# A change to a kernel

A Trainium2 kernel in raw Bass. Each change is traced through the code before it is run; then its result is given, and at the end why.

## The inputs

From the reference program:

~~~python
D_MODEL = 1024
BATCH = 1
SEQ = 512
DEPTH = 1
CHUNK = 64
EPS = 1e-6
ATT_HEADS = 16
ATT_KV_HEADS = 2
HEAD_DIM = 64
ATT_GROUP = ATT_HEADS // ATT_KV_HEADS
ATT_WIDTH = ATT_HEADS * HEAD_DIM
KV_WIDTH = ATT_KV_HEADS * HEAD_DIM
WINDOW = 128
WINDOW_CHUNKS = WINDOW // CHUNK
KEY_BLOCK = (WINDOW_CHUNKS + 1) * CHUNK
ROPE_DIM = HEAD_DIM // 4
ROPE_THETA = 500000.0
SG_BLOCK = 128
SG_GROUPS = 8
SG_WIDTH = 1024
SG_GROUP_WIDTH = SG_WIDTH // SG_GROUPS
N_BRANCHES = 2
IN_SIZES = [ATT_WIDTH, KV_WIDTH, KV_WIDTH, ATT_WIDTH,
            SG_WIDTH, SG_WIDTH, SG_WIDTH,
            N_BRANCHES * D_MODEL]
IN_WIDTH = int(sum(IN_SIZES))
IN_SPLITS = [int(s) for s in np.cumsum(IN_SIZES)[:-1]]
N_META = 16
D_MIX = D_MODEL
D_POOL = D_MIX // 4
POOL_WINDOWS = (2, 4, 8, 16)
POOL_GROUPS = len(POOL_WINDOWS)
POOL_GW = D_POOL // POOL_GROUPS
D_CONV = D_MIX // 4
CONV_K = 31
D_RNN = D_MIX - D_POOL - D_CONV
RG_HEADS = 8
RG_HD = D_RNN // RG_HEADS
RG_CONV_K = 4
RG_C = 8.0
def setup_inputs(seed=0):
    out = dict(first_inputs(seed))
    for name, value in second_inputs(seed + 1).items():
        if name != "x":
            out[name + "_2"] = value
    return out
def setup_inputs(seed=0):
    import zlib
    import numpy as np
    out = dict(_drawn_inputs(seed))
    spreads = {}
    factors = {'b_merge': 23.925,
     'att_sinks': 48.332,
     'sg_ln_g': 8.0,
     'sg_ln_b': 40.453,
     'convb_dw_b_2': 5.869,
     'convb_ln_g_2': 3.67,
     'convb_ln_b_2': 8.0,
     'rg_b_a_2': 62.499,
     'rg_b_x_2': 42.084,
     'sg_b': 3.02}
    for name, (base, spread) in spreads.items():
        noise = np.random.default_rng([zlib.crc32(name.encode()), seed]).standard_normal(out[name].shape)
        drawn = base * np.exp(spread * noise) if base else spread * noise
        out[name] = __import__('jax').numpy.asarray(drawn.astype(out[name].dtype))
    for name, factor in factors.items():
        out[name] = (out[name] * factor).astype(out[name].dtype)
    return out
~~~

## The kernel

This version passes the check below. Parts that the changes do not touch are left out, as marked.

~~~python
import concourse.bass as bass
from concourse import mybir
from contextlib import ExitStack
F32 = mybir.dt.float32
R32 = mybir.dt.float32r
ALU = mybir.AluOpType
ACT = mybir.ActivationFunctionType
AX = mybir.AxisListType
D = 1024
S = 512
# ... lines 11 to 17 stand in the diff
    def restart(self):
        self.count = dict.fromkeys(self.count, 0)
    def kind(self, name):
        return next(("all" + k for k in KINDS if name.endswith(k)), name)
    def done(self, name, key=None, by=1):
        kind = self.kind(name)
        if kind not in self.sems:
            self.sems[kind] = self.new_sem("s_" + kind)
        self.count[kind] = self.count.get(kind, 0) + by
        self.value[name, key] = self.count[kind]
        return self.sems[kind], by
class Waits:
    def __init__(self, engine, book):
        self.engine, self.book, self.passed = engine, book, {}
    def wait_ge(self, name, key=None):
        kind = self.book.kind(name)
        value = self.book.value[name, key] if key is not None else self.book.count[kind]
        if self.passed.get(kind, 0) < value:
            self.passed[kind] = value
            self.engine.wait_ge(self.book.sems[kind], value)
class CountOnly:
# ... lines 39 to 41 left out
    scalar_tensor_tensor = tensor_copy = memset = reciprocal = bn_stats = bn_aggr = tensor_reduce = nothing
    stream_shuffle = tensor_tensor_scan = dma_start = nothing
class NoWaits:
    def wait_ge(self, name, key=None):
        pass
def weight_blocks():
    blocks, tiles = [], []
    def cols(nm, r0, c0, n, kk=8, per=2):
        for c in range(n):
            tiles.extend((len(blocks), i) for i in range(per))
            blocks.append((nm, r0, c0 + 1024 // kk * per * c, kk, per))
# ... lines 53 to 89 left out
P11, P_7, P12, P_5, P_6, P_3, P_4 = range(7)
def build(nc, t):
    with ExitStack() as ctx:
# ... lines 93 to 101 left out
        P = sb("P", [128, 2048])
# ... lines 103 to 108 left out
        sm = sb("sm", [128, 224])
        with ExitStack() as first:
# ... lines 111 to 113 left out
            F3f = first.enter_context(nc.sbuf_tensor("F3", [128, 4096], F32))[:]
            raw = first.enter_context(nc.sbuf_tensor("raw", [128, 2, 8, 256], F32))
        X = sb("X", [128, 8, 512])
# ... lines 117 to 121 left out
        ps = ctx.enter_context(nc.psum_tensor("ps", [128, 8, 512], F32))
# ... lines 123 to 135 left out
        rw = sm[:, 208:224].rearrange("p (c k) -> p c k", c=4)
        xn = F1f.rearrange("p (t c) -> p t c", t=4)
        rows = [F3f[:, 128 * i:128 * i + 128] for i in range(3)]
# ... lines 139 to 142 left out
        sinkb, rr = sm[:, 0:16], sm[:, 20:24]
# ... lines 144 to 146 left out
        out_v = t["out"][0].rearrange("(t p) c -> p t c", p=128)
# ... lines 148 to 153 left out
        v_pieces = [(0, Vt[:], (slice(0, 4), slice(0, 2))), (64, Mv, (slice(0, 2), slice(0, 2))),
# ... lines 155 to 162 left out
        sinks4 = sm[:, 64:80].rearrange("p (j b t) -> p j b t", j=4, b=2)
# ... lines 164 to 167 left out
        def at_small(i):
# ... lines 169 to 171 left out
            ng, rs, rd = [sm[:, c + 4 * n:c + 4 * n + 4].rearrange("p (b t) -> p b t", b=2) for n in range(3)]
# ... lines 173 to 175 left out
        mv = sm[:, 112:120].rearrange("p (t s) -> p t s", t=4)
# ... lines 177 to 191 left out
        gf2 = sm[:, 196:204]
        dk = [sm[:, 150 + 4 * i:154 + 4 * i] for i in range(6)]
        c8n, c8p = dk[4], dk[5]
        v1, rc = sm[:, 130:138], sm[:, 138:146]
        mu, va, m2 = sm[:, 184:188], sm[:, 188:192], sm[:, 192:196]
# ... lines 197 to 210 left out
        p_on, p_r = sm[:, 104:105], (sm[:, 105:106], sm[:, 106:107])
# ... lines 212 to 215 left out
        tmpf = tmp[:].rearrange("p i n -> p (i n)")
        ones_r, sums_h, sums_l = Ah[:, 4096:4224], x_part[:, 0:512], x_part[:, 512:1024]
        Z = X[:].rearrange("p k n -> p (k n)").rearrange("p (t c) -> p t c", t=4)
        Y = F1f.rearrange("p (r c t n) -> p r c t n", r=2, c=2, t=2)
        Hl_flat = Hl[:].rearrange("p k n -> p (k n)")
        by4 = lambda ap: ap.rearrange("p (k n) -> p k n", k=4)
        by2 = lambda ap: ap.rearrange("p (k n) -> p k n", k=2)
        x_parts = [tuple(by4(a[:, c:c + 1024]) for c in (o, o + 1024))
                   for a, o in ((Hl_flat, 0), (Hl_flat, 2048), (x_part, 0))]
        x_sum = by4(tmpf[:, 2048:3072])
        x_sum7 = by4(x_sum_7[:])
        quarters = {(0, 0): F2f[:, 0:2048], (1, 0): F2f[:, 2048:4096], (0, 1): w12_w22[:, 0:2048],
                    (1, 1): tmpf[:, 0:2048]}
        w_sum3 = [by2(P[:, 1024:2048]), by2(w12_w22[:, 2048:3072])]
        acc = [by2(F4f[:, 1024 * i:1024 * i + 1024]) for i in range(4)]
        acc_of = {P11: 0, P_7: 1, P_5: 2, P_6: 3}
        kept = {P11: acc[3], P_7: acc[1], P12: by2(x_sum_7[:]), P_5: by2(P[:, 1024:2048])}
# ... lines 233 to 239 stand in the diff
            _, _, _, kk, per = blocks[blk]
            return raw[:, blk % 2].rearrange("p k n -> p (k n)")[:, 0:1024 * per].rearrange("p (k n) -> p k n", k=kk)
        def quarter(q, r, h):
            return by2(quarters[q, r][:, 1024 * h:1024 * h + 1024])
        def raw_tile(j):
            blk, i = tiles[j]
            if blk is None:
                _, n, h = i
                if n == P_7:
                    return w_sum3[h]
                return quarter(*{P11: (0, 0), P12: (1, 0), P_3: (1, 1)}.get(n, (0, 1)), h)
            n = 1024 // blocks[blk][3]
            return raw_block(blk)[:, :, n * i:n * i + n]
        def tile_rows(j):
            return 2 if tiles[j][0] is None else blocks[tiles[j][0]][3]
        def in_w_last(j):
            return tiles[j][0] is None and tiles[j][1][:2] == (3, P_3)
        def turn_of(j):
            m = j - J_UP - 8
            return m - 2 if j >= down_tile(3, P_4, 0) else m
# ... lines 260 to 272 left out
        def w_sum_name(n, h):
            return f"w_sum7{h}" if n == P_7 else f"w_sum{h}"
        def low_ready(j):
            return ("w_low" if tiles[j][0] is None else "lo"), j
        def last_tile(blk):
            return max(j for j in range(n_tiles) if tiles[j][0] == blk)
        def pair_banks(j):
            return (0, 1) if (j - J_IN2) % 2 == 0 else (2, 3)
        def up_tile(part, n):
            return J_UP + 22 * part + n
        def down_tile(part, n, h):
            return J_UP + 22 * part + 8 + 2 * n + h
        def up_bank(part, n):
            if part == 0 and n < 2:
                return 4 + n
            return 2 * ((9 * part + n // 2) % 2) + n % 2
        def down_bank(part, n, r):
# ... lines 290 to 295 stand in the diff
            return {P11: x_half(0, 0), P_7: x_sum7, P12: x_half(0, 1), P_4: x_half(1, 1)}.get(n, x_sum)
        def x_slot(part, n):
            return x_parts[(7 * part + n) % 3]
        def y_half(rows, cols):
            return Y[:, rows, cols]
        def y_row(r, c0, n):
            return Y[:, r // 2, c0 // 512, r % 2, c0 % 512:c0 % 512 + n]
        def slot(u):
            return tmp[:, u % 7, 0:512]
        U_Q, U_ZA, U_PV, U_GATE, U_GS, U_SGO, U_META = 2, 10, 18, 34, 42, 50, 58
        def slot_free(u):
            u -= 7
            if u < U_Q:
                return ("k_low", 1) if u == 0 else ("v_turned", 0)
            if U_GATE <= u < U_GS:
                n = u - U_GATE
                return "drained", J_GATE + 4 * (n // 2) + 2 + n % 2
# ... lines 313 to 316 left out
        def sync_program(e, w):
            def load_block(blk):
                nm, r0, c0, kk, per = blocks[blk]
                src = t[nm][0][r0:r0 + 128 * kk, c0:c0 + 1024 // kk * per].rearrange("(k p) n -> p k n", p=128)
# ... lines 321 to 323 left out
            def load_first(h):
                nm, r0, c0, _, _ = blocks[0]
                src = t[nm][0][r0 + 512 * h:r0 + 512 * h + 512, c0:c0 + 256].rearrange("(k p) n -> p k n", p=128)
                e.dma_start(raw_block(0)[:, 4 * h:4 * h + 4], src).then_inc(*b.done(f"first_in{h}", 0, 16))
            for n, (k0, k1) in enumerate(((0, 2), (2, 4), (4, 8))):
                c = slice(128 * k0, 128 * k1)
# ... lines 330 to 342 left out
            for nm in ("final_g", "mix_norm_g_2", "mlp_norm_g_2", "final_norm_g_2", "b_merge", None, "pool_scale_2",
# ... lines 344 to 350 left out
                e.dma_start(rows[1][at_row:at_row + n], src.rearrange("(k p) -> k p", p=128)).then_inc(
                    *b.done("vec_in", at_row, 16))
                at_row += n
            for c in range(4):
                e.dma_start(rows[1][88 + 4 * c:92 + 4 * c], t["rg_conv_w_2"][0][:, 128 * c:128 * c + 128]).then_inc(
                    *b.done("vec_in", ("rw", c), 16))
            for c in range(2):
                e.dma_start(rows[2][31 * c:31 * c + 31], t["convb_dw_w_2"][0][:, 128 * c:128 * c + 128]).then_inc(
# ... lines 359 to 399 left out
            for part in range(4):
# ... lines 401 to 410 left out
                else:
                    w.wait_ge(*low_ready(down_tile(part - 1, P11, 0)))
                    w.wait_ge(*low_ready(down_tile(part - 1, P11, 1)))
                    load_quarter(part, 0, 0)
                    w.wait_ge(*low_ready(down_tile(part - 1, P_7, 0)))
                    w.wait_ge(*low_ready(down_tile(part - 1, P_7, 1)))
                    load_7(part)
                    w.wait_ge(*low_ready(down_tile(part - 1, P12, 0)))
                    w.wait_ge(*low_ready(down_tile(part - 1, P12, 1)))
                    w.wait_ge("w_sum_v", (part - 1, P_4, 1))
                    load_quarter(part, 1, 0)
                    w.wait_ge(*low_ready(down_tile(part - 1, P_3, 0)))
                    w.wait_ge(*low_ready(down_tile(part - 1, P_3, 1)))
                    load_quarter(part, 1, 1)
                    w.wait_ge(*low_ready(down_tile(part - 1, P_4, 1)))
                    load_quarter(part, 0, 1)
                load_block(up + 2)
                load_block(up + 3)
                if part == 0:
                    w.wait_ge("mlp_mean", 0)
# ... lines 431 to 440 stand in the diff
                w.wait_ge("hi", j)
                kk = blocks[tiles[j][0]][3]
                ks = list(ks)
                order = []
                for part in (ks[:len(ks) - tail], ks[len(ks) - tail:]):
                    order += [(k, w_hi, x) for k in part for x in (xh, xl)] + [(k, w_lo, xh) for k in part]
                for g, banks in enumerate(groups):
                    for ev in free[g:g + 1]:
                        w.wait_ge(*ev)
                    for n, (k, of, x) in enumerate(order):
                        if (g, n) in between:
                            between[g, n]()
                        w.wait_ge(*x_ready(k))
                        if of is w_lo:
                            w.wait_ge("lo", j)
                        for bk, c0, c1 in banks:
                            mm = e.matmul(ps[:, bk, 0:c1 - c0], of(j)[:, k % kk, 128 * g:128 * g + 128], x[:, k, c0:c1],
# ... lines 458 to 488 left out
            def spread(bank, name):
                c = {"row": 0, "mix": 8, "row2": 16, "mean": 24, "dev": 32}[name]
# ... lines 491 to 503 left out
            e.transpose(ps[:, 3, 0:8], rows[0][0:8], ident[0:8, 0:8]).then_inc(*b.done("gn_turned", 0))
# ... lines 505 to 533 left out
            for j in range(J_Q, J_ZA):
# ... lines 535 to 541 left out
                if j == 6:
                    w.wait_ge("vec_in", ("cw", 1))
                    w.wait_ge("rotated", 2)
                    e.transpose(ps[:, 6, 0:104], rows[1][0:104], ident[0:104, 0:104])
                    e.transpose(ps[:, 6, 128:190], rows[2][0:62], ident[0:62, 0:62]).then_inc(*b.done("vec_turned", 0))
# ... lines 547 to 551 left out
            e.matmul(ps[:, 7, 128:144], ones[0:16, :], sm[0:16, 26:42], start=True, stop=True).then_inc(
# ... lines 553 to 573 left out
            def probs_turn(i):
                p, u = i // 4, i % 2
                pieces = [(1, 0), (0, 0)] if p == 0 else [(0, 0), (1, 1), (0, 1), (1, 0)]
                whole = 1 if p == 0 else 2
# ... lines 578 to 583 left out
                for n, (h, k) in enumerate(pieces):
                    for part in range(2):
                        mm = e.transpose(ps4[:, 6 if n < whole else 7, part, h], Pf[:, u, part, h, 128 * k:128 * k + 128],
# ... lines 587 to 630 left out
            def sg_mix(i, h):
# ... lines 632 to 636 left out
                for g in range(4 * h, 4 * h + 4):
                    c = slice(128 * g, 128 * g + 128)
# ... lines 639 to 713 left out
            def conv_spreads():
                w.wait_ge("x1_kept", 2)
                spread(4, "mean")
# ... lines 717 to 785 left out
            def down(part, n):
                xh, xl = x_slot(part, n)
                kept = n in (P_3, P_4)
# ... lines 789 to 792 left out
                for h, low, r in turns:
# ... lines 794 to 796 left out
                    fresh = not (kept and part)
                    if h == 0 and low == 0 and fresh:
                        w.wait_ge(*down_free(part, n, r))
                    for k, x in ([(k, xh) for k in ks] if low else [(k, x) for x in (xh, xl) for k in ks]):
                        if x is xl:
                            w.wait_ge("a_low", (part, n))
# ... lines 803 to 807 left out
                        mm = e.matmul(ps[:, down_bank(part, n, r), :], x[:, k, 128 * r:128 * r + 128], of(j)[:, k % 2],
                                      start=(first and fresh), stop=(last and not (kept and part < 3)))
                    if low and (h or r):
                        mm.then_inc(*b.done("products", (j, r)))
            def down_free(part, n, r):
                if n == P_4:
# ... lines 814 to 818 left out
                last = {P12: P11, P_5: P_7, P_6: P12}[n]
                return ("kept", (last, r)) if part == 3 else ("down_out", (part, last, r))
            for part in range(4):
                for n in range(8):
# ... lines 823 to 825 left out
                    else:
                        free = (("down_out", (part - 1, P_5 if n < 2 else P_6, n % 2)) if n < 4 else
# ... lines 828 to 837 left out
            xh, xl = x_slot(3, P_4)
            w.wait_ge("a_low", (3, P_4))
            order = [(k, w_hi, x) for k in range(4) for x in (xh, xl)] + [(k, w_lo, xh) for k in range(4)]
            for r, c0, c1, bk in ((0, 0, 512, 6), (1, 0, 256, 7), (1, 256, 512, down_bank(3, P_5, 0))):
                if bk < 4:
                    w.wait_ge("kept", (P_5, 0))
                for m, (k, of, x) in enumerate(order):
                    j = down_tile(3, P_4, k // 2)
# ... lines 846 to 848 left out
                    mm = e.matmul(ps[:, bk, 0:c1 - c0], x[:, k, 128 * r:128 * r + 128], of(j)[:, k % 2, c0:c1],
                                  start=(m == 0 and bk < 4), stop=(m == 11))
                mm.then_inc(*b.done("last_products", (2 + r, c0 // 256)))
        def scalar_program(e, w):
            def copy(out, src, scale=1.0):
                return e.activation(out, src, ACT.Copy, scale=scale)
            def cast(j):
# ... lines 856 to 858 left out
                else:
                    part, n, h = i
                    if n in (P11, P12, P_3):
                        w.wait_ge(f"quarter{int(n != P11)}{int(n == P_3)}_in", part)
                    else:
                        by_dve = n == P_4 or (n, h) == (P_6, 1)
# ... lines 865 to 874 left out
                copy(w_hi(j), raw_tile(j)).then_inc(*b.done("hi", j))
            def x_high(k):
                w.wait_ge("gn_set", 0)
                w.wait_ge("x_turned", k)
                copy(Hh[:, k], ps[:, 4 + k % 4, :], g_n[:, k:k + 1]).then_inc(*b.done("x_high", k))
            def first_high(i):
                w.wait_ge("first_in1", 0)
                copy(whi[:, i, 4:8], raw_block(0)[:, 4:8, 128 * i:128 * i + 128]).then_inc(*b.done("hi", i))
            def identity(key):
                copy(id_r, ident[:]).then_inc(*b.done("id_set", key))
            def table(fn):
                e.activation(sm[:, 107:108], ones[:, 0:1], fn)
            e.dma_start(ident[:], t["c_ident"]).then_inc(*b.done("ident_in", 0, 16))
            e.dma_start(rows[0][0:8], t["norm_g"][0].rearrange("(k p) -> k p", p=128)).then_inc(*b.done("gn_in", 0, 16))
            w.wait_ge("ones_set", 0)
            e.activation(sm[:, 25:26], ones[:, 0:1], ACT.Sqrt)
# ... lines 891 to 898 left out
            e.activation(rr, rr, ACT.Sqrt).then_inc(*b.done("row_factor", 0))
            def q_high(k):
                j, e2 = k // 2, k % 2
                w.wait_ge("rotated", k + 1)
                for part in range(2):
                    o, y = 64 * part, q_at(part)[:, j, :, e2]
                    src = slot(U_Q + k)[o:o + 64].rearrange("p (n c) -> p n c", n=8)
                    copy(y[o:o + 64], src).then_inc(*b.done("q_high", (k, part)))
            def v_copies(n):
                o, dst, tg = v_pieces[n]
                w.wait_ge("v_low", 0)
                for i, d in enumerate((0, 64)):
                    copy(dst[d:d + 64], f(vv[o:o + 64])[:, *tg]).then_inc(*b.done("v_copied", 2 * n + i))
            def k_high(g):
                o, x = 64 * g, 64 - 64 * g
                w.wait_ge("rotated", 0)
                copy(kdh[o:o + 64, g], slot(0)[o:o + 64]).then_inc(*b.done("k_high", g))
                w.wait_ge("k_high", g)
                copy(kdh[x:x + 64, g], f(kdh[o:o + 64, g])).then_inc(*b.done("k_copied", (g, "high")))
                w.wait_ge("k_low", g)
                copy(kdl[x:x + 64, g], f(kdl[o:o + 64, g])).then_inc(*b.done("k_copied", g))
# ... lines 920 to 939 left out
            mss = sm[0:16, 24:25]
# ... lines 941 to 943 left out
            e.activation(mss, mss, ACT.Sqrt).then_inc(*b.done("meta_factor", 0))
# ... lines 945 to 953 left out
            def exps(i):
# ... lines 955 to 960 left out
                for part in range(2):
                    for h in range(2):
                        c0, _, W = span_of(p, h)
                        e.activation(Pf[:, u, part, h, c0:c0 + W], s_b[:, part, h, 0:W], ACT.Exp, bias=ng[:, part, h:h + 1],
                                     scale=0.125, accum_out=rs[:, part, h:h + 1])
                e.activation(es, es, ACT.Exp).then_inc(*b.done("exps", i))
            def probs_high(i):
# ... lines 968 to 970 left out
                if i < 4:
                    copy(pth4[:, 0, :, 1], ps4[:, 6, :, 1]).then_inc(*b.done("probs_high", (i, 0)))
                    copy(pth4[:, 1, :, 0], ps4[:, 7, :, 0]).then_inc(*b.done("probs_high", (i, 1)))
                else:
                    copy(pth[:, 0], ps[:, 6, :]).then_inc(*b.done("probs_high", (i, 0)))
                    copy(pth[:, 1], ps[:, 7, :]).then_inc(*b.done("probs_high", (i, 1)))
            def half_moved(i):
                w.wait_ge("values", i)
                w.wait_ge(*slot_free(U_PV + i))
                copy(slot(U_PV + i)[0:64], ps[64:128, 3, :]).then_inc(*b.done("half_moved", i))
# ... lines 981 to 992 left out
            def att_high(n):
                w.wait_ge("att_out", 15)
                copy(A8h[:, n], F2[:, n]).then_inc(*b.done("att_high", n))
            def sg_values(h):
                w.wait_ge("row_factor", 0)
                for r, bk in enumerate(((4, 1, 2, 0), (5, 6, 7, 3))[h]):
                    w.wait_ge("products", (J_V + 4 * h + 3, r))
                    e.activation(vt[:, r, 512 * h:512 * h + 512], ps[:, bk, :], ACT.Gelu,
                                 scale=rr[:, r:r + 1]).then_inc(*b.done("sg_v", (h, r)))
# ... lines 1002 to 1019 left out
            e.activation(mv[:, :, 1], mv[:, :, 1], ACT.Sqrt).then_inc(*b.done("sg_factor", 0))
# ... lines 1021 to 1024 left out
            def vn_high(i):
# ... lines 1026 to 1028 left out
                copy(vnh, vn).then_inc(*b.done("vn_high", i))
# ... lines 1030 to 1051 left out
            for n in range(8):
                cast(60 + n)
                if n == 2:
                    w.wait_ge("small_in", "all")
                    w.wait_ge("sg_products", (3, 1))
                    copy(sh, smallw).then_inc(*b.done("small_high", 0))
# ... lines 1058 to 1063 left out
                copy(A8h[:, n], F4[:, n]).then_inc(*b.done("sg_high", n))
            def x_again(k):
                w.wait_ge("x_again_turned", k)
                w.wait_ge("sg_low", k)
                copy(F4[:, k], ps[:, 4 + k % 2, :]).then_inc(*b.done("x_again_set", k))
# ... lines 1069 to 1071 left out
            for n in range(8):
# ... lines 1073 to 1077 left out
                copy(Hh[:, n], F1[:, n]).then_inc(*b.done("y_high", n))
# ... lines 1079 to 1081 left out
            copy(AMh[:, :, 0:16], tm).then_inc(*b.done("meta_high", 0))
# ... lines 1083 to 1089 left out
            def side(c, k):
# ... lines 1091 to 1096 left out
                copy(dst, ub[:, c, k:k + 512], cw[:, c, k:k + 1]).then_inc(*b.done("side", (c, k)))
            def conv_start(c):
                w.wait_ge("drained", VALUE2[c])
                w.wait_ge(*(("rescaled", 3) if c else ("r2_rows", 0)))
                e.activation(ps[:, 6 + c, :], ub[:, c, 0:512], ACT.Identity, scale=cw[:, c, 0:1],
# ... lines 1102 to 1105 left out
            def xc_first(c):
                w.wait_ge("drained", CX2[c])
                e.activation(xc[:, c], cxp[:, c, 0:SM], ACT.Identity, scale=rw[:, c, 0:1],
                             bias=rc_b[:, c:c + 1]).then_inc(*b.done("xc_first", c))
            def xc_high(c):
                w.wait_ge("xc_set", c)
                copy(gin[c][0], xc[:, c]).then_inc(*b.done("xc_high", c))
# ... lines 1113 to 1119 left out
            def decays(c0):
                w.wait_ge("decay", 0)
                for c in (c0, c0 + 1):
# ... lines 1123 to 1125 left out
                    e.activation(w_set[c % 2][2], w_set[c % 2][0], ACT.Tanh, scale=c8p[:, c:c + 1]).then_inc(
                        *b.done("rec_tanh", c))
                for c in (c0, c0 + 1):
                    w.wait_ge("rec_tanh", c)
                    e.activation(w_set[c % 2][0], w_set[c % 2][0], ACT.Exp, scale=c8n[:, c:c + 1]).then_inc(
                        *b.done("rec_decay", c))
                for c in (c0, c0 + 1):
# ... lines 1133 to 1135 left out
            def roots(c0):
                for c in (c0, c0 + 1):
                    w.wait_ge("rec_factor", c)
                    e.activation(w_set[c % 2][2], w_set[c % 2][2], ACT.Sqrt).then_inc(*b.done("rec_root", c))
            def pool_high(c):
                w.wait_ge("pool_mixed", c)
                copy(Hh[:, c], pl[:, c, 16:SM]).then_inc(*b.done("pool_high", c))
            def pool_out(c):
                w.wait_ge("pool_products", c)
                copy(Hh[:, c], ps[:, 4 + c, :], psc[:, c:c + 1]).then_inc(*b.done("pool_out_high", c))
# ... lines 1146 to 1148 left out
            def cg_high(c):
                w.wait_ge("cg_times", c)
                copy(Hh[:, 4 + c], at_cg(c)).then_inc(*b.done("cg_high", c))
            def x1_keep(m):
                w.wait_ge("products", (J_OUT2 + 1 + m // 2, m % 2))
                w.wait_ge("rec_root", m)
                copy(cxp[:, m, 0:512], ps[:, X1_BANKS[m], :]).then_inc(*b.done("x1_kept", m))
            cast(84)
            w.wait_ge("means", 0)
            e.activation(rc, rc, ACT.Sqrt).then_inc(*b.done("row_factors", 0))
# ... lines 1159 to 1163 left out
            copy(R1s, ps[:, 7, :]).then_inc(*b.done("r1_set", 0))
# ... lines 1165 to 1244 left out
            e.activation(va, va, ACT.Sqrt).then_inc(*b.done("conv_dev", 0))
            for c in range(2):
                w.wait_ge("conv_normed", c)
                e.activation(cv[:, c], cv[:, c], ACT.Silu, scale=cl_g[:, c:c + 1], bias=cl_b[:, c:c + 1]).then_inc(
                    *b.done("conv_silu", c))
            for c in range(2):
                w.wait_ge("conv_silu", c)
                copy(Hh[:, 2 + c], cv[:, c]).then_inc(*b.done("conv_in_high", c))
            cast(103)
            w.wait_ge("conv_products", 1)
            for m in range(2):
                copy(Hh[:, 2 + m], ps[:, 4 + m, :]).then_inc(*b.done("conv_high", m))
            def u3_high(m):
                w.wait_ge("x1_late", m)
                w.wait_ge("products", (J_OUT2 - 1, 0))
                copy(A8h[:, m], F3[:, m], g_u[:, m:m + 1]).then_inc(*b.done("u3_high", m))
# ... lines 1261 to 1273 left out
            def residual(n):
# ... lines 1275 to 1277 left out
                copy(Y[:, :, n // 4, :, 128 * (n % 4):128 * (n % 4) + 128], src).then_inc(*b.done("residual_set", n))
            def a_high(part, n):
                if n in (P11, P12, P_4):
                    w.wait_ge("act_set", (part, 3 if n == P11 else 7))
                else:
                    w.wait_ge("x_sum", (part, n))
# ... lines 1284 to 1288 left out
                copy(x_slot(part, n)[0], x_operand(n)).then_inc(*b.done("a_high", (part, n)))
            cast(106)
            w.wait_ge("products", (J_UP - 1, 3))
            copy(ones_r, ones[:]).then_inc(*b.done("mlp_ones", 0))
# ... lines 1293 to 1298 left out
            copy(sums_h, sq[2]).then_inc(*b.done("mlp_sums_high", 0))
            cast(108)
            w.wait_ge("mlp_inverse", 0)
            e.activation(RB, RB, ACT.Sqrt).then_inc(*b.done("mlp_factor", 0))
# ... lines 1303 to 1305 left out
            def keep(n):
                for r in range(2):
                    bank = ps[:, down_bank(3, n, r), :]
                    w.wait_ge("products", (down_tile(3, n, 1), r))
                    w.wait_ge("vector_step", "spread")
                    if n in less:
                        copy(less[n][:, r], bank, -1.0).then_inc(*b.done("less", (n, r)))
                    copy(kept[n][:, r], bank).then_inc(*b.done("kept", (n, r)))
# ... lines 1314 to 1329 left out
            for part in range(4):
# ... lines 1331 to 1341 left out
                for i in range(14):
                    j = down_tile(part, 0, 0) + i + 4
                    if i == 6:
                        if part == 3:
                            keep(P12)
                        a_high(part, P_3)
                    if i == 8:
                        if part == 3:
                            keep(P_5)
                        a_high(part, P_4)
                    if j < n_tiles and not in_w_last(j):
                        cast(j)
                    if i in (0, 2, 3):
                        a_high(part, {0: P12, 2: P_5, 3: P_6}[i])
                    if part == 3 and i in (2, 3):
                        keep(P11 if i == 2 else P_7)
            def square(r, c0, n, o, total):
                return e.activation(F2f[:, o:o + n], y_row(r, c0, n), ACT.Square, accum_out=total)
            def last_square(r, i, c0, n):
                w.wait_ge("last_added", (r, i))
                total = R3[:, 0:1] if i else ssq[:, 2 * r + 1:2 * r + 2]
                square(r, c0, n, 2048 + 512 * r + c0 % 512, total).then_inc(*b.done("last_square", (r, i)))
            def factor(rows):
# ... lines 1365 to 1374 stand in the diff
                w.wait_ge("y11_in", P12)
                first_square(r)
            for r in range(2):
                last_square(r, 0, 512, 512)
# ... lines 1379 to 1395 stand in the diff
            def low(out, src, high):
                return e.tensor_tensor(out, src, f(high), ALU.subtract)
            def scaled(out, bk, R, j):
                e.tensor_tensor(out, ps[:, bk, :], R, ALU.mult).then_inc(*b.done("drained", j))
            e.memset(rows[1], 0.0).then_inc(*b.done("rows_zero", 0))
            e.memset(ones[:], 1.0).then_inc(*b.done("ones_set", 0))
            w.wait_ge("gn_turned", 0)
            e.tensor_copy(g_n, ps[:, 3, 0:8]).then_inc(*b.done("gn_set", 0))
            w.wait_ge("first_in0", 0)
            for i in (1, 0):
                e.tensor_copy(whi[:, i, 0:4], raw_block(0)[:, 0:4, 128 * i:128 * i + 128]).then_inc(
                    *b.done("first_hi_v", i))
            def x_low(k):
                w.wait_ge("gn_set", 0)
                w.wait_ge("x_high", k)
                e.scalar_tensor_tensor(Hl[:, k], ps[:, 4 + k % 4, :], g_n[:, k:k + 1], f(Hh[:, k]), ALU.mult,
                                       ALU.subtract).then_inc(*b.done("x_low", k))
# ... lines 1413 to 1431 left out
            e.reciprocal(rr, rr).then_inc(*b.done("mean_inverse", 0))
# ... lines 1433 to 1491 left out
            e.tensor_copy(sm[:, 208:224], ps[:, 6, 88:104])
# ... lines 1493 to 1499 left out
            mss, md = sm[0:16, 24:25], sm[0:16, 26:42]
# ... lines 1501 to 1503 left out
            e.reciprocal(mss, mss).then_inc(*b.done("meta_inverse", 0))
# ... lines 1505 to 1509 left out
            e.tensor_copy(sm[:, 42:58], ps[:, 7, 128:144]).then_inc(*b.done("meta_set", 0))
# ... lines 1511 to 1539 left out
            def values(i):
                p, j = i // 4, i % 4
                w.wait_ge("half_moved", i)
                for part in (1, 0):
                    o, x = 64 * part, slice(256 * part, 256 * part + 256)
# ... lines 1545 to 1564 left out
            def softmax(i):
# ... lines 1566 to 1569 left out
                e.reciprocal(rd, den).then_inc(*b.done("softmax", i))
# ... lines 1571 to 1601 left out
            e.reciprocal(mv[:, :, 1], mv[:, :, 1]).then_inc(*b.done("sg_inverse", 0))
# ... lines 1603 to 1632 left out
            def mixed(i, h):
                cut = slice(512 * h, 512 * h + 512)
# ... lines 1635 to 1647 left out
            for h in range(2):
                o, c0 = 64 * h, 64 * h
                e.tensor_copy(wt[o:o + 64, :, 0, c0:], w4[o:o + 64, :, c0:]).then_inc(*step())
                w.wait_ge("vector_step")
                low(wt[o:o + 64, :, 1, c0:], w4[o:o + 64, :, c0:], wt[o:o + 64, :, 0, c0:]).then_inc(
# ... lines 1653 to 1686 left out
            def decay():
# ... lines 1688 to 1694 left out
                e.reciprocal(a[2], a[2]).then_inc(*step())
# ... lines 1696 to 1756 left out
            for o, constants_ in ((0, (0.0, 0.5, 0.125)), (64, (1.0, 0.25, 0.0625))):
                for i, value in enumerate(constants_):
                    e.memset(sm[o:o + 64, 104 + i:105 + i], value).then_inc(*b.done("pool_factors", (o, i)))
# ... lines 1760 to 1764 left out
            e.reciprocal(rc[:, 0:4], v1[:, 0:4]).then_inc(*step())
# ... lines 1766 to 1770 left out
            e.reciprocal(v1[:, 4:8], v1[:, 4:8]).then_inc(*step())
# ... lines 1772 to 1778 left out
            e.tensor_copy(Rb[:, 0:16], sm[:, 42:58]).then_inc(*b.done("r2_set", 0))
# ... lines 1780 to 1958 left out
            e.reciprocal(va, va).then_inc(*b.done("conv_inverse", 0))
            spread_parts("mean", 24, mu)
            w.wait_ge("conv_dev", 0)
            spread_parts("dev", 32, va)
            w.wait_ge("spread", "mean")
# ... lines 1964 to 2008 left out
            e.reciprocal(RB, RB).then_inc(*b.done("mlp_inverse", 0))
            def act(part, n):
                j = up_tile(part, n)
                if n == 0:
                    w.wait_ge(*(("a_low", (part - 1, P_4)) if part else ("products", (J_UP - 1, 3))))
# ... lines 2014 to 2017 left out
            def x_sums(part, n):
                one, other, old = {P_7: (x_half(1, 0), x_half(0, 0), None), P_5: (x_half(1, 0), x_half(1, 1), None),
                                   P_6: (x_half(0, 0), x_sum, P_5), P_3: (x_half(0, 1), x_sum, P_6)}[n]
                w.wait_ge("act_set", (part, 3 if n == P_7 else 7))
                if old is not None:
                    w.wait_ge("a_low", (part, old))
                elif part:
                    w.wait_ge("a_low", (part - 1, P_3))
                e.tensor_tensor(x_operand(n), one, other, ALU.subtract).then_inc(*b.done("x_sum", (part, n)))
            def a_low(part, n):
                w.wait_ge("a_high", (part, n))
                low(x_slot(part, n)[1], x_operand(n), x_slot(part, n)[0]).then_inc(*b.done("a_low", (part, n)))
            def w_sum(part, n, h):
                q, r, old = (1, 1, P_5) if n == P_6 else (1, 0, P_6)
# ... lines 2032 to 2042 left out
            def out(part, n):
                for r in range(2):
                    bank = ps[:, down_bank(part, n, r), :]
                    y = y_half(0, 0)[:, r] if n == P12 else acc[acc_of[n]][:, r]
                    w.wait_ge("products", (down_tile(part, n, 1), r))
                    signal = b.done("down_out", (part, n, r))
                    if n != P12 and part == 0:
# ... lines 2050 to 2053 left out
            def last_sum():
                w.wait_ge("y11_in", P11)
                w.wait_ge("shared_in", P_5)
                for r in range(2):
                    w.wait_ge("products", (down_tile(3, P_6, 1), r))
                    e.tensor_tensor(acc[3][:, r], ps[:, down_bank(3, P_6, r), :], less[P11][:, r], ALU.add).then_inc(
                        *b.done("down_out", (3, P_6, r)))
# ... lines 2061 to 2064 left out
            for part in range(4):
                for n in range(8):
                    act(part, n)
                    if part == 3 and n < 6:
                        w.wait_ge("down_out", (2, P_6, 1))
# ... lines 2070 to 2075 left out
                    if n == 4:
                        a_low(part, P11)
                    if n == 5:
                        a_low(part, P_7)
# ... lines 2080 to 2082 left out
                x_sums(part, P_5)
                w_low(part, 4)
                a_low(part, P12)
# ... lines 2086 to 2089 left out
                a_low(part, P_5)
                x_sums(part, P_6)
# ... lines 2092 to 2094 left out
                w_sum(part, P_6, 1)
                a_low(part, P_6)
                w_low(part, 8)
                if part < 3:
                    out(part, P12)
                x_sums(part, P_3)
                if part < 3:
                    w_sum(part, P_4, 0)
                    a_low(part, P_3)
                    w_low(part, 9)
                    w_sum(part, P_4, 1)
# ... lines 2106 to 2108 left out
                    a_low(part, P_4)
                    w_low(part, 13)
                    out(part, P_5)
                    out(part, P_6)
                else:
                    w_low(part, 9)
                    w_sum(part, P_4, 0)
                    w_sum(part, P_4, 1)
                    a_low(part, P_3)
                    w_low(part, 12)
                    a_low(part, P_4)
                    w_low(part, 13)
                    last_sum()
            by_row = ssq.rearrange("p (r s) -> p r s", s=2)
            def last_add(r, i, bk, c0, n):
                y = y_row(r, c0, n)
                w.wait_ge(*(("products", (down_tile(3, P_3, 1), r)) if r < 2 else ("last_products", (r, i))))
                e.tensor_tensor(y, ps[:, bk, 0:n], y, ALU.add).then_inc(*b.done("last_added", (r, i)))
            def first_means(r):
                w.wait_ge("first_square", r)
                w.wait_ge("first_square", r + 1)
                e.tensor_scalar(v4[:, r:r + 2], by_row[:, r:r + 2, 0], 1.0 / D, EPS, ALU.mult, ALU.add).then_inc(
                    *b.done("first_means", r))
            def last_mean(rows, total, i=0):
                so_far, mean = v4[:, rows], v4[:, 4 + rows.start:4 + rows.stop]
                last = rows.start < 3 or i == 1
                for r in range(rows.start, rows.stop):
                    w.wait_ge("last_square", (r, i))
                w.wait_ge(*(("vector_step",) if i else ("first_means", rows.start // 2 * 2)))
                e.scalar_tensor_tensor(mean if last else so_far, total, 1.0 / D, so_far, ALU.mult, ALU.add).then_inc(
                    *step())
# ... lines 2140 to 2158 stand in the diff
            w.wait_ge("a_low", (3, P_4))
            last_add(0, 0, down_bank(3, P_3, 0), 512, 512)
            times_g(0)
# ... lines 2162 to 2181 stand in the diff
                for part in range(2 * h, 2 * h + 2):
                    k = slice(2 * part, 2 * part + 2)
                    ins = e.tensor_tensor(wlo[:, i, k], raw_block(0)[:, k, 128 * i:128 * i + 128], f(whi[:, i, k]),
                                          ALU.subtract)
                    ins.then_inc(*b.done("lo", ("first", i, part)))
                if h:
                    b.value["lo", i] = b.count["lo"]
            def low(j):
                kk = tile_rows(j)
                n = 1024 // kk
                if low_ready(j)[0] != "lo":
                    return
                w.wait_ge("hi", j)
                for part in range(4):
                    cut = ((slice(part * kk // 4, (part + 1) * kk // 4), slice(None)) if kk >= 4
                           else (slice(None), slice(part * n // 4, (part + 1) * n // 4)))
                    ins = e.tensor_tensor(w_lo(j)[:, *cut], raw_tile(j)[:, *cut], f(w_hi(j))[:, *cut], ALU.subtract)
# ... lines 2199 to 2222 left out
            def w_sum(part, n, h):
                q, r = {P_7: (1, 1), P_5: (0, 0), P_6: (1, 1)}[n]
                if n == P_7:
                    w.wait_ge("quarter7_in", (part, 1))
                elif n == P_5:
                    w.wait_ge("quarter01_in", part)
                else:
                    w.wait_ge(*low_ready(down_tile(part, P_5, h)))
                r0, c0 = 1024 * part + 512 * q + 256 * h, 512 * r
                src = t["w_down_2"][0][r0:r0 + 256, c0:c0 + 512].rearrange("(k p) n -> p k n", p=128)
# ... lines 2233 to 2276 left out
            for part in range(4):
# ... lines 2278 to 2281 left out
                w_sum(part, P_5, 0)
                low(up_tile(part, 7))
                w_sum(part, P_5, 1)
                w_sum(part, P_6, 0)
                if part < 3:
                    lows(up_tile(part + 1, 0), up_tile(part + 1, 5))
            def add_to(name, y, src, n, after=None):
                if after is not None:
                    w.wait_ge(name, after)
                if n != P_6:
                    w.wait_ge("kept", (n, 1))
                e.dma_start(y, src, accum_op=ALU.add).then_inc(*b.done(name, n, 16))
            w.wait_ge("vector_step", "spread")
            add_to("y11_in", y_half(0, 0), kept[P11], P11)
            add_to("y22_in", y_half(1, 1), kept[P_7], P_7)
            w.wait_ge("less", (P_7, 1))
            add_to("y21_in", y_half(1, 0), less[P_7], P_7)
            add_to("y11_in", y_half(0, 0), kept[P12], P12, P11)
# ... lines 2300 to 2321 stand in the diff
        gpsimd_program(CountOnly(), NoWaits())
        tensor_program(CountOnly(), NoWaits())
        b.restart()
        block = ctx.enter_context(nc.Block())
        @block.sync
        def _(e):
            sync_program(e, Waits(e, b))
        @block.scalar
        def _(e):
            scalar_program(e, Waits(e, b))
        @block.vector
        def _(e):
            vector_program(e, Waits(e, b))
        @block.gpsimd
        def _(e):
            gpsimd_program(e, Waits(e, b))
        @block.tensor
# ... lines 2339 to 2377 left out
~~~

## The check

Each version is built for the chip and then run in the instruction-level simulator with its race detector on. The run must end, and the outputs must be finite and agree with the reference within bounds. A version can fail by a data race, a semaphore race, a deadlock, NaN or inf, wrong values, a read of memory that it has not written, or a refusal by the build. The simulator fills memory that was never written with NaN and refuses most reads of bytes that still belong to an earlier tile. The race detector takes semaphore waits and drains, with what follows from them, as order. Queue order serves between TensorE's matmuls and transposes, except in the row-tile case below; on another engine it does not order a compute instruction's write after an earlier compute instruction's read, whatever the distance. It also counts as data races, when nothing orders them, two engines on one PSUM bank and 32-partition quadrant, reads included; two matmuls from different row tiles of one tiling mode into one bank and quadrant; and two Pool instructions in which different Q7 cores both read or both write the same 16 partitions, the cores being counted from each operand's start partition. A wait on an engine's compute instruction covers its earlier compute instructions. Most reads of SBUF or PSUM bytes last written under another tensor's name are refused, padding included.

## Change 1, to the kernel above

~~~diff
--- before.py
+++ after.py
@@ -11,7 +11,7 @@
 NM = 16
 SM = S + NM
 EPS = 1e-6
-KINDS = ("_high", "_low", "_inverse", "_turned", "_products", "_gelu", "_silu", "_copied")
+KINDS = ("_high", "_low", "_inverse", "_turned", "_products", "_gelu", "_silu")
 class Book:
     def __init__(self, new_sem):
         self.new_sem, self.sems, self.count, self.value = new_sem, {}, {}, {}
@@ -233,7 +233,7 @@
         less = {P11: acc[0], P_7: acc[2]}
         gl = P[:, 0:1024]
         R3, R4 = sm[:, 176:180], sm[:, 180:184]
-        ssq, v4 = sm[:, 146:154], sm[:, 154:162]
+        ssq = sm[:, 146:154]
         blocks, tiles = weight_blocks()
         n_tiles = len(tiles)
         def raw_block(blk):
@@ -290,6 +290,7 @@
             if n in (P_3, P_4):
                 return (4 if n == P_3 else 6) + r
             return 2 * ((9 * part + 4 + n) % 2) + r
+        v4 = ps[:, down_bank(3, P_5, 1), 0:8]
         def x_half(rows, features):
             return X[:, 4 * features:4 * features + 4, 256 * rows:256 * rows + 256]
         def x_operand(n):
@@ -431,10 +432,10 @@
                     load_7(0)
                     row = t["final_norm_g_2"].rearrange("(a n) -> a n", a=1).broadcast_to([128, 1024])
                     e.dma_start(gl, row).then_inc(*b.done("final_g_in", 0, 16))
-            for side, r, c0, c1 in (("left", 0, 0, 512), ("right", 0, 512, 1024), ("whole", 1, 0, 1024), ("left", 2, 0, 512),
-                                    ("right", 2, 512, 1024), ("left", 3, 0, 512)):
-                w.wait_ge("scaled_" + side, r)
-                e.dma_start(out_v[:, r, c0:c1], Z[:, r, c0:c1]).then_inc(*b.done("stored", (side, r), 16))
+            for by, r, c0, c1 in (("vector", 2, 0, 512), ("scalar", 2, 512, 1024), ("vector", 3, 0, 512), ("vector", 1, 0, 1024),
+                                  ("scalar", 0, 0, 1024)):
+                w.wait_ge("scaled_" + by, r)
+                e.dma_start(out_v[:, r, c0:c1], Z[:, r, c0:c1]).then_inc(*b.done("stored", (by, r), 16))
             w.wait_ge("stored", "all")
         def tensor_program(e, w):
             def product(j, groups, xh, xl, x_ready, ks=range(8), free=(), start=True, stop=True, tail=0, between={}):
@@ -1365,10 +1366,12 @@
                 w.wait_ge("final_inverse", rows.start)
                 e.activation(R4[:, rows], v4[:, 4 + rows.start:4 + rows.stop], ACT.Sqrt).then_inc(
                     *b.done("final_factor", rows.start))
-            def scale_right(r):
+            def scale(r, c0):
                 w.wait_ge("final_factor", r)
-                w.wait_ge(*(("last_times", 0) if r == 0 else ("first_times", r)))
-                copy(Z[:, r, 512:1024], Z[:, r, 512:1024], R4[:, r:r + 1]).then_inc(*b.done("scaled_right", r))
+                w.wait_ge("times_g_by_pool", (r, c0))
+                if r == 0:
+                    w.wait_ge("times_g", 0)
+                copy(Z[:, r, c0:1024], Z[:, r, c0:1024], R4[:, r:r + 1]).then_inc(*b.done("scaled_scalar", r))
             def first_square(r):
                 square(r, 512 * (r // 2), 512, 512 * r, ssq[:, 2 * r:2 * r + 1]).then_inc(*b.done("first_square", r))
             for r in range(2):
@@ -1379,17 +1382,17 @@
             w.wait_ge("y22_in", P_6)
             first_square(2)
             first_square(3)
+            last_square(2, 0, 0, 512)
             factor(slice(0, 2))
-            last_square(2, 0, 0, 512)
-            scale_right(0)
             last_square(3, 0, 0, 256)
             factor(slice(2, 3))
             last_square(3, 1, 256, 256)
-            scale_right(2)
+            scale(2, 512)
             factor(slice(3, 4))
-            scale_right(3)
-            w.wait_ge("scaled_right", 3)
+            scale(3, 512)
+            w.wait_ge("scaled_scalar", 3)
             e.dma_start(out_v[:, 3, 512:1024], Z[:, 3, 512:1024]).then_inc(*b.done("stored", "all", 16))
+            scale(0, 0)
         def vector_program(e, w):
             def step():
                 return b.done("vector_step")
@@ -2140,19 +2143,16 @@
                 if last:
                     w.wait_ge("vector_step")
                     e.reciprocal(mean, mean).then_inc(*b.done("final_inverse", rows.start))
-            def scale(r):
-                w.wait_ge("final_factor", r)
-                if r == 0:
-                    w.wait_ge("y11_in", P12)
-                for i in range(max(r - 1, 0)):
-                    w.wait_ge("last_added", (r, i))
-                w.wait_ge("a_low", (3, P_4))
-                e.scalar_tensor_tensor(Z[:, r, 0:512], y_row(r, 0, 512), R4[:, r:r + 1], gl[:, 0:512], ALU.mult,
-                                       ALU.mult).then_inc(*b.done("scaled_left", r))
             def times_g(r):
                 w.wait_ge("last_added", (r, 0))
                 e.tensor_tensor(Z[:, r, 512:1024], y_row(r, 512, 512), gl[:, 512:1024], ALU.mult).then_inc(
-                    *b.done("last_times", r))
+                    *b.done("times_g", r))
+            def scale_left(r):
+                w.wait_ge("final_factor", r)
+                for i in range(r - 1):
+                    w.wait_ge("last_added", (r, i))
+                e.scalar_tensor_tensor(Z[:, r, 0:512], y_row(r, 0, 512), R4[:, r:r + 1], gl[:, 0:512], ALU.mult,
+                                       ALU.mult).then_inc(*b.done("scaled_vector", r))
             w.wait_ge("down_out", (3, P_6, 1))
             add(y_half(0, 1), acc[3])
             w.wait_ge("final_g_in", 0)
@@ -2162,20 +2162,24 @@
             w.wait_ge("y21_in", P_5)
             add(y_half(1, 0), acc[3], ALU.subtract)
             last_add(1, 0, down_bank(3, P_3, 1), 512, 512)
+            w.wait_ge("kept", (P_5, 1))
+            first_means(0)
             times_g(1)
-            first_means(0)
             last_add(2, 0, 6, 0, 512)
             last_mean(slice(0, 2), by_row[:, 0:2, 1])
             last_add(3, 0, 7, 0, 512)
-            scale(0)
+            first_means(2)
+            last_mean(slice(2, 3), by_row[:, 2:3, 1])
             w.wait_ge("last_added", (3, 0))
             last_add(3, 1, down_bank(3, P_5, 0), 256, 256)
-            first_means(2)
-            last_mean(slice(2, 3), by_row[:, 2:3, 1])
+            scale_left(2)
             last_mean(slice(3, 4), by_row[:, 3:4, 1])
             last_mean(slice(3, 4), R3[:, 0:1], 1)
-            scale(2)
-            scale(3)
+            scale_left(3)
+            w.wait_ge("final_factor", 0)
+            w.wait_ge("times_g", 1)
+            w.wait_ge("times_g_by_pool", (1, 0))
+            e.tensor_scalar(Z[:, 1], Z[:, 1], R4[:, 1:2], None, ALU.mult).then_inc(*b.done("scaled_vector", 1))
         def gpsimd_program(e, w):
             def first_low(i, h):
                 w.wait_ge(*(("hi", i) if h else ("first_hi_v", i)))
@@ -2300,22 +2304,20 @@
             w.wait_ge("less", (P11, 1))
             add_to("shared_in", less[P11], kept[P_5], P_5)
             add_to("y21_in", y_half(1, 0), kept[P_5], P_5, P_7)
+            def times_g(r, c0):
+                e.tensor_tensor(Z[:, r, c0:c0 + 512], y_row(r, c0, 512), gl[:, c0:c0 + 512], ALU.mult).then_inc(
+                    *b.done("times_g_by_pool", (r, c0)))
+            w.wait_ge("final_g_in", 0)
+            w.wait_ge("x_sum", (3, P_6))
+            w.wait_ge("y11_in", P12)
+            for r in range(2):
+                times_g(r, 0)
             w.wait_ge("down_out", (3, P_6, 1))
             add_to("y22_in", y_half(1, 1), acc[3], P_6, P_7)
-            def times_g(r, c0):
-                e.tensor_tensor(Z[:, r, c0:c0 + 512], y_row(r, c0, 512), gl[:, c0:c0 + 512], ALU.mult).then_inc(
-                    *b.done("first_times", r))
-            w.wait_ge("final_g_in", 0)
             w.wait_ge("a_low", (3, P_4))
-            w.wait_ge("y11_in", P12)
-            times_g(1, 0)
             w.wait_ge("y22_in", P_6)
             for r in range(2, 4):
                 times_g(r, 512)
-            w.wait_ge("final_factor", 0)
-            w.wait_ge("first_times", 1)
-            w.wait_ge("last_times", 1)
-            e.tensor_scalar(Z[:, 1], Z[:, 1], R4[:, 1:2], None, ALU.mult).then_inc(*b.done("scaled_whole", 1))
         sync_program(CountOnly(), NoWaits())
         scalar_program(CountOnly(), NoWaits())
         vector_program(CountOnly(), NoWaits())
~~~

### Trace

1. Hunks in order.
 - `KINDS` loses `"_copied"`: `v_copied` and `k_copied` no longer share one counter.
 - `ssq` stays in `sm`; `v4` leaves `sm[:, 154:162]`.
 - `v4 = ps[:, down_bank(3, P_5, 1), 0:8]`: the means now live in PSUM.
 - The sync store loop is rekeyed to `scaled_vector` / `scaled_scalar`.
 - Scalar: `scale_right` becomes `scale(r, c0)`; `last_square(2, ...)` moves ahead of `factor(slice(0, 2))`; row 0 is scaled last.
 - Vector: `scale` becomes `scale_left`; `first_means` calls move; row 1's final scaling arrives from Pool.
 - Pool: `times_g(0,0)` and `(1,0)` move up; the row 1 scaling goes.

2. `KINDS`. Names that matched the suffix now fall through `next(..., name)` to themselves. Each `done` records a value under its own name's counter and `wait_ge` looks up the same kind, so values remain consistent. The printed producers, `v_copies` and `k_high`, are both Scalar. This costs one more semaphore; the total cannot be formed from the printed lines.

3. Which bank holds `v4`? P_5 is 3, so `2 * ((27 + 4 + 3) % 2) + 1` = 2*0+1 = bank 1. Eight fp32 columns: 0..3 running sums, 4..7 means. Part 3's other banks: P11 2,3; P_7 0,1; P12 2,3; P_6 2,3; P_3 4,5; P_4 6,7 plus bank 0 for row 3's second half (`down_bank(3, P_5, 0)`). After P_5, TensorE therefore leaves bank 1 alone.

4. Is the P_5 result out of bank 1 before the first mean lands there? `keep(P_5)` reads bank 1 at r=1 on Scalar, signalling `kept (P_5, 1)`, and P_5 is not in `less`, so that is one read. Vector has the new `w.wait_ge("kept", (P_5, 1))` directly before `first_means(0)`. That read in turn waited on `products` for r=1. The first write into bank 1 is ordered after both TensorE and Scalar.

5. Operand legality. `first_means` reads `by_row` from SBUF and writes fp32 to PSUM. `last_mean` reads `total` from SBUF and `so_far` from PSUM: one PSUM tensor input, where the Trainium skill's PSUM page allows one. `reciprocal` goes PSUM to PSUM, and `factor` is a Scalar read of PSUM into `R4` in `sm`. All legal; each column is written before it is read.

6. With `v4` in one bank, every Vector access to it and every Scalar `factor` read must be mutually ordered, even on different columns. The PSUM page says a different address in the same bank and quadrant still collides, and the check counts an unordered pair as a data race. List the two streams.
 Vector: A `first_means(0)` writes cols 0:2; B `last_mean(0:2)` writes 4:6 and the reciprocal signals `final_inverse 0`; `last_add(3, 0, 7, ...)`; C `first_means(2)` writes cols 2:4; D `last_mean(2:3)` writes col 6, signals `final_inverse 2`; `last_add(3, 1, bank 0)`; `scale_left(2)`; E `last_mean(3:4)` twice, signals `final_inverse 3`; `scale_left(3)`.
 Scalar: `first_square(2)`, `first_square(3)`, `last_square(2,0)`, F0 `factor(0:2)` reads cols 4:6, `last_square(3,0)`, F2 `factor(2:3)` reads col 6, `last_square(3,1)`, `scale(2,512)`, F3 `factor(3:4)` reads col 7.

7. The forward edges: F0 waits `final_inverse` 0, so it follows A and B. F2 waits key 2 and follows D. F3 follows E. All three hold.

8. The backward edges, last first. F3 has no later Vector access to bank 1. Is F2 ordered before E? `scale_left(2)` opens with `w.wait_ge("final_factor", r)` at r=2, and F2 signals exactly that, so E, which Vector issues after that wait, follows F2. This one closes.

9. Is F0 ordered before C? C waits `first_square 2` and `first_square 3`. Both precede F0 on Scalar, so their completion says nothing of F0. The instruction between B and C, `last_add(3, 0, 7, ...)`, waits `last_products (3, 0)` from TensorE; the Scalar signals its printed chain waits on, such as `kept (P_5, 0)`, come before the squares. No `final_factor` wait stands on Vector before C: `scale(0)`, which had one in this place, has been removed, and its replacement for row 0 is on Scalar.

10. Does D get an edge from F0? `last_mean(2:3)` waits `last_square (2, 0)`. The diff moved that instruction to before `factor(slice(0, 2))`, so it too is earlier than F0. A wait on an engine's compute instruction covers its earlier compute instructions, not later ones. Hence F0's read of bank 1 and the writes of C, and D's reads and writes, are unordered, on all four quadrants. The first edge after F0 is `scale_left(2)`, too late. Vector may be in C while Scalar is in the square root.

11. Remaining places. Pool's early `times_g(0,0)` and `(1,0)` write `X` chunks 0 and 2. Readers of features 0 are P11, P_7, P_5 and P_6 operands; `w.wait_ge("x_sum", (3, P_6))` covers the last, and `a_low` on Vector had already waited on P11's `a_high`. The y operands there are covered by `y11_in P12`.

12. Stores. Vector signals `scaled_vector` in order 2, 3, 1 and Scalar signals `scaled_scalar` in order 2, 3, 0; the sync loop waits with those keys. Row 1 waits on `final_factor 0`, its own `times_g 1` and Pool's `(1, 0)`; row 0 on `times_g_by_pool (0, 0)` and `times_g 0`. `scale(2,512)` and `scale(3,512)` wait Pool's matching keys. Every half is stored once, and no wait cycle appears: Scalar's F0 needs B and the squares before it, and Vector's `scale_left(2)` needs F2, which needs D and `last_square(3,0)`, both earlier.

13. Weighing: values and liveness look sound, and the one fault met is the pair in steps 9 and 10, present on every schedule as a missing order. The forecast is that the race detector reports Scalar's read in `factor(slice(0, 2))` against Vector's `first_means(2)` or `last_mean(slice(2, 3))` in PSUM bank 1.

Verdict before the run: it fails with a data race (chance of passing: 7 in 100).

### Result

The version failed with a data race.

~~~text
PsumBankConflict: PSUM bank conflict (core 0): DVE WRITE(ps) and the earlier Activation READ(ps) both use PSUM bank 1, partitions 0-31, and nothing orders them: the earlier instruction is Activation instruction #654 and engine DVE is only synchronized with Activation instructions through #652.
Prior Instruction I-1639 : ACT Activation wait:S[s_all_inverse]>=6 out=[dt.float32@sm_set+180:[[224, 128], [1, 2]]] in=[dt.float32@ps_set+516:[[4096, 128], [1, 2]], 0, 1, 0] func=ActivationFunctionType.Sqrt  update:S[s_final_factor]++1
Current Instruction I-3534 : DVE TensorScalarPtr wait:S[s_first_square]>=4 out=[dt.float32@ps_set+514:[[4096, 128], [1, 2]]] in=[dt.float32@sm_set+150:[[224, 128], [2, 2]], 0.0009765625, 0.000001] op0=AluOpType.mult reverse0=False op1=AluOpType.add reverse1=False apply_transpose=False is_tensor_scalar_addr=False is_scalar_tensor_tensor=False is_tensor_tensor_scan=False negate_second_output=False  update:S[s_first_means]++1
~~~

## Trying a fix

Step 9 found it: I-1639 is `factor(slice(0, 2))`, Activation #654, reading offset 516; I-3534 is `first_means(2)`, writing 514. DVE's knowledge ends at #652, the second square. A `final_factor` wait before that write supplies the missing edge, also covering step 10's pair.

~~~diff
--- before.py
+++ after.py
@@ -2169,4 +2169,5 @@
             last_mean(slice(0, 2), by_row[:, 0:2, 1])
             last_add(3, 0, 7, 0, 512)
+            w.wait_ge("final_factor", 0)
             first_means(2)
             last_mean(slice(2, 3), by_row[:, 2:3, 1])
~~~

The new wait puts `first_means(2)` and all later Vector accesses to bank 1 after the first Scalar factor read. That read needs only the row 0 and 1 means and squares of additions already issued, so no cycle arises. No semaphore or space is added. `scale_left(2)` already orders the second factor read before row 3's mean. What remains is a hidden fault in the moved Pool products or a left-out line; steps 11 and 12 make it unlikely. Chance of passing: 91 in 100.

The patched version passed the check.

The pass confirms the cause and the forecast; the patched version was not run on a chip. The try's "second square" is `first_square(3)`, the second of the pair in step 6's list and the fourth count of `s_first_square`. The patch cures the fault: the wait stands directly before the first Vector write that could meet the row 0 and 1 factor read, so a later place would be too late. It gives up the overlap of that read with `first_means(2)` and `last_mean(slice(2, 3))` and keeps the rest of the change. The printed lines show no other place to mend.

## Why change 1 failed

The deciding rule comes from the stated check and the Trainium skill's page "PSUM — Partial Sum Buffer": two engines on one bank and quadrant collide, reads included, whatever the address. Before the change `v4` lay in `sm`, where that rule does not reach.

A chip would be harmed if the two accesses overlap in time: the page reports that a ScalarE read beside a VectorE write raises `PSUM_COLLISION`, and that colliding reads mostly return wrong data. Whether they overlap in this kernel was not measured.

The trace in hindsight. The forecast before the first run was right, by the real cause. Steps 9 and 10 decided it, and they hold but for one example in step 9. TensorE waits for `kept (P_5, 0)` only at the third group of products, `last_products (3, 1)`, after `last_products (3, 0)` is issued. The Scalar signals behind `(3, 0)`, such as the `a_high` that `a_low (3, P_4)` waited for, also come before the squares, so the missing edge stands.

Step 10's further pair, with `last_mean(slice(2, 3))`, is not named by the message. The code supports it, and the patched version orders it too, since that mean comes after the new wait on Vector.

Step 2 says that the semaphore total "cannot be formed from the printed lines"; this version was built and ran, so the result settles that doubt. Step 11 takes the earlier Vector order for P11 for granted, and the printed `a_low` calls bear it out.

Step 1 is false in one detail. On Pool only `times_g(1, 0)` moves up, while `times_g(0, 0)` is new there, since row 0's left half was multiplied by `gl` in Vector's removed `scale(0)`. The verdict does not rest on it.

To carry over. When scratch values move from SBUF into one PSUM bank, check every pair of accesses by two engines to the same 32-partition quadrant of that bank in both directions, disjoint columns included, and look for waits that a removed block used to carry.
